# A change to a kernel

A Trainium2 kernel in raw Bass. Each change is traced through the code before it is run; then its result is given, and at the end why.

## The inputs

From the reference program:

~~~python
D_MODEL = 2048
BATCH = 1
SEQ = 256
DEPTH = 1
CHUNK = 64
QUERY_BLOCK = 128
SB_HEADS = 8
SB_HEAD_DIM = 128
MLA_HEADS = 8
MLA_NOPE_DIM = 128
MLA_ROPE_DIM = 64
MLA_V_DIM = 128
MLA_Q_RANK = 768
MLA_KV_RANK = 512
N_BRANCHES = 2
D_FF = -(-8 * D_MODEL // (3 * 256)) * 256
ROPE_THETA = 10000.0
NORM_EPS = 1e-6
NEG_INF = -1e30
SB_WIDTH = SB_HEADS * SB_HEAD_DIM
MLA_QK_DIM = MLA_NOPE_DIM + MLA_ROPE_DIM
IN_WIDTHS = [SB_WIDTH, SB_WIDTH, SB_WIDTH, MLA_Q_RANK, MLA_KV_RANK, MLA_ROPE_DIM, N_BRANCHES * D_MODEL]
D_IN = int(sum(IN_WIDTHS))
IN_OFFSETS = [int(o) for o in np.cumsum(IN_WIDTHS)[:-1]]
DEPTH_2 = 2
GRID_W = 64
N_MIXERS = 2
BLOCK_Q = 128
CHUNK_2 = 128
RMS_EPS = 1e-6
LN_EPS = 1e-5
A_HEADS = 16
A_KV_HEADS = 4
A_HEAD_DIM = D_MODEL // A_HEADS
A_GROUP = A_HEADS // A_KV_HEADS
A_WIDTH = A_HEADS * A_HEAD_DIM
A_KV_WIDTH = A_KV_HEADS * A_HEAD_DIM
A_IN = 2 * A_WIDTH + 2 * A_KV_WIDTH
R_HEADS = 8
R_QK_DIM = D_MODEL // R_HEADS
R_V_DIM = 2 * R_QK_DIM
def setup_inputs(seed=0):
    out = dict(first_inputs(seed))
    for name, value in second_inputs(seed + 1).items():
        if name != "x":
            out[name + "_2"] = value
    return out
def setup_inputs(seed=0):
    import zlib
    import numpy as np
    out = dict(_drawn_inputs(seed))
    spreads = {}
    factors = {'q_norm': 2.935, 'attn_q_gain_2': 8.0, 'attn_k_gain_2': 8.0}
    for name, (base, spread) in spreads.items():
        noise = np.random.default_rng([zlib.crc32(name.encode()), seed]).standard_normal(out[name].shape)
        drawn = base * np.exp(spread * noise) if base else spread * noise
        out[name] = __import__('jax').numpy.asarray(drawn.astype(out[name].dtype))
    for name, factor in factors.items():
        out[name] = (out[name] * factor).astype(out[name].dtype)
    return out
~~~

## The kernel

This version passes the check below. Parts that the changes do not touch are left out, as marked.

~~~python
from contextlib import ExitStack
import numpy as np
import concourse.bass as bass
from concourse import mybir
F32, F32R, I32 = mybir.dt.float32, mybir.dt.float32r, mybir.dt.int32
ALU = mybir.AluOpType
ACT = mybir.ActivationFunctionType
AX = mybir.AxisListType
ds = bass.ds
P = 128
T = 2
TOK = T * P
D = 2048
DK = D // P
SB_H, HD = 8, 128
MLA_H, ROPE, QK_DIM = 8, 64, 192
# ... lines 17 to 20 left out
EPS, LN_EPS = 1e-6, 1e-5
ALPHA = (2.0 * 2) ** 0.25
BIG = -1e30
RSQRT_SEED = float(0x5F3759DF)
ROUND = 12582912.0
PI_F = 3.1415925
R = 4
UE = 1024
CW = 512
UNITS = {}
_n = 0
for _name, _u in [("qkv", 6 * 8), ("lat", 3 * 8), ("uq", 4 * 3), ("ukv", 4 * 2), ("gate", 8 * 8), ("mix", 4 * 8),
                  ("out", 2 * DK), ("up", 11 * 16), ("down", 2 * D_FF // P), ("aqkv", 6 * 8), ("ag", 4 * 8),
                  ("aout", 2 * DK), ("ret", 4 * 48), ("rout", 2 * 32)]:
# ... lines 35 to 40 stand in the diff
    if not (isinstance(value, int) and value <= 0):
        eng.wait_ge(sem, value)
def repeat(eng, n, body, own=None, last=False):
    if own:
        own.enter()
    body(0)
    if own:
        own.measured()
    end = n - 1 if last else n
    if end > 1:
        with eng.Fori(1, end) as i:
            if own:
                own.at(i)
            body(i)
    if last:
        if own:
            own.at(n - 1)
        body(n - 1)
    if own:
        own.leave(n)
class Own:
    def __init__(self, eng, sem):
        self.eng, self.sem = eng, sem
        self.base, self.k, self.i, self.per = 0, 0, 0, 0
# ... lines 65 to 70 stand in the diff
        self.mark(instruction)
        self.wait()
    def enter(self):
        self.base, self.k, self.i, self.per = self.base + self.k, 0, 0, 0
    def measured(self):
        self.per = self.k
# ... lines 77 to 81 left out
        self.base, self.k, self.i, self.per = self.base + n * self.per, 0, 0, 0
def slot_of(base, i, per):
    return base % R, base // R + i * (per // R), base + i * per
def build(nc, x, xT, positions, g_pre, w_in, b_gate, g_lat, w_uq, w_ukv, w_o_sb, w_o_mla, w_out, g_post_mix,
# ... lines 86 to 88 left out
    gates_dram = nc.dram_tensor("gates_scratch", (TOK, 2 * D), F32, kind="Internal").ap()
    with ExitStack() as ctx:
# ... lines 91 to 99 left out
        def put(name, shape, dt):
            t = place(name, shape, dt, top[0])
            n = 4
            for s in shape[1:]:
                n *= s
            top[0] += -(-n // 32) * 32
            return t
        raw = put("raw", [P, R, UE], F32)
        whi = put("whi", [P, R, UE], F32R)
        wlo = put("wlo", [P, R, UE], F32R)
        xh = put("xh", [P, DK, TOK], F32R)
        xl = put("xl", [P, DK, TOK], F32R)
        s0 = put("s0", [P, T, CW], F32)
        s1 = put("s1", [P, T, CW], F32)
        ident = put("ident", [P, P], F32)
# ... lines 115 to 120 left out
        gffn_c = put("gffn_c", [P, DK], F32)
# ... lines 122 to 125 left out
        rlat = put("rlat", [P, 4], F32)
        r2 = put("r2", [P, 2], F32)
        ssum = put("ssum", [P, 16], F32)
        rs_v = put("rs_v", [P, 16], F32)
        rs_y = put("rs_y", [P, 16], F32)
# ... lines 131 to 136 stand in the diff
        stats = put("stats", [P, 2, 4, 6], F32)
        mv = put("mv", [P, 2, 2], F32)
        lg = put("lg", [P, 16], F32)
        h0 = top[0]
        h = place("h", [P, T, D], F32, h0)
# ... lines 142 to 157 left out
        W = h0 + 86 * K
# ... lines 159 to 183 left out
        gbc1 = place("gbc1", [P, D], F32, W)
        tmp1 = place("tmp1", [P, D], F32, W + 8 * K)
# ... lines 186 to 188 left out
        gbc2 = place("gbc2", [P, D], F32, h0 + 64 * K)
        tmp2 = place("tmp2", [P, D], F32, h0 + 72 * K)
# ... lines 191 to 207 left out
        lng1 = place("lng1", [P, 2, D], F32, h0 + 64 * K)
# ... lines 209 to 222 left out
        lng2 = place("lng2", [P, 2, D], F32, h0 + 32 * K)
        acc = ctx.enter_context(nc.psum_tensor("acc", [P, 2, T, CW], F32))
        aux = ctx.enter_context(nc.psum_tensor("aux", [P, 4, CW], F32))
        banks = [acc[:, 0, 0], acc[:, 0, 1], acc[:, 1, 0], acc[:, 1, 1], aux[:, 0], aux[:, 1], aux[:, 2], aux[:, 3]]
        whole = [acc[:].rearrange("p a b c -> p (a b c)"), aux[:].rearrange("p a c -> p (a c)")]
        names = {}
        def sem(name):
            if name not in names:
                names[name] = ctx.enter_context(nc.semaphore(name))
            return names[name]
        landed = [sem(f"weights_landed{s}") for s in range(R)]
        hi_done, lo_done, used = sem("hi_done"), sem("lo_done"), sem("unit_used")
        consts, act_own, dve_own = sem("consts"), sem("act_own"), sem("dve_own")
        block = ctx.enter_context(nc.Block())
        @block.sync
        def _(sp):
            def load(base, i, per, src, width):
                slot, turn, n = slot_of(base, i, per)
                at_least(sp, lo_done, n - R + 1)
                if width == UE:
                    dst = raw[:, slot]
                else:
                    dst = raw[:, slot, 0:2 * width].rearrange("p (k n) -> p k n", k=2)
                sp.dma_start(dst, src).then_inc(landed[slot], 16)
            def chunk(base, i, per, w, units, col, width=CW, row0=0):
                for u in range(units):
                    src = w[row0 + u * 2 * P:row0 + (u + 1) * 2 * P, ds(col, width)].rearrange("(k p) n -> p k n", p=P)
                    load(base + u, i, per, src, width)
            def rows(name, n_kt, w):
                def body(i):
# ... lines 253 to 272 left out
            def up(i):
# ... lines 274 to 278 left out
            repeat(sp, 4, lambda i: chunk(UNITS["ag"], i, 8, a_w_in, 8, i * CW + 3072))
            rows("aout", DK, a_w_out)
            def ret(i):
                cols = [i * CW, i * CW + 2048, i * 1024 + 4096, i * 1024 + 4608, i * 1024 + 8192, i * 1024 + 8704]
                for c, col in enumerate(cols):
# ... lines 284 to 290 stand in the diff
                for dst, src in pairs:
                    pool.dma_start(dst, src).then_inc(sem(name), 16)
            bring("x_in", [(xT_raw[:], xT.rearrange("(k p) t -> p k t", p=P)), (gpre_c[:], g_pre),
                           (x_tok[:], x.rearrange("(t p) n -> p t n", p=P))])
            bring("consts", [(ident[:], c_ident), (gffn_c[:], g_ffn), (glat_c[:], g_lat),
                             (pos_i[:], positions), (invf[:], c_invf.partition_broadcast(P))])
            bring("masks", [(s1[:, 0, 0:P], c_ntri), (s1[:, 0, P:2 * P], c_nones), (s1[:, 1, 0:384], c_mask_sb),
                            (s0[:, 0], c_mask_mla)])
# ... lines 299 to 313 stand in the diff
                              (dist[:, 1], c_dist_b.rearrange("(t p) n -> p t n", p=P)),
# ... lines 315 to 323 stand in the diff
                pe.matmul(dst, lh, rh, start=start, stop=False, skip_group_check=True)
                pe.matmul(dst, lh, rl, start=False, stop=False, skip_group_check=True)
                return pe.matmul(dst, ll, rh, start=False, stop=stop, skip_group_check=True)
            def unit(base, i, per, pair, kt0, n_kt, sh=xh, sl=xl, width=CW):
                slot, turn, n = slot_of(base, i, per)
                pe.wait_ge(lo_done, n + 1)
                for k in range(2):
                    for t in range(T):
                        tok = slice(t * P, (t + 1) * P)
# ... lines 333 to 335 left out
                last.then_inc(used, 1)
# ... lines 337 to 342 left out
            def rows(name, n_kt, sh, sl):
                def body(i):
                    for k in range(2):
                        pe.wait_ge(sem(name + "_stage"), i * 2 + k + 1)
                        for half in range(2):
                            slot, turn, n = slot_of(UNITS[name] + 2 * k + half, i, 4)
                            pe.wait_ge(lo_done, n + 1)
                            for c in range(2):
                                for t in range(T):
                                    tok = slice(t * P, (t + 1) * P)
                                    cols = slice(c * CW, (c + 1) * CW)
                                    last = three(banks[4 * t + 2 * half + c], sh[:, k, tok], sl[:, k, tok],
# ... lines 355 to 361 stand in the diff
                pe.wait_ge(sem(name + "_evA"), c + 1)
                pe.wait_ge(sem(name + "_evD"), c + 1)
                at_least(pe, sem(name + "_cpA"), c)
# ... lines 365 to 493 left out
            def mla_logits(n, hh):
                pe.wait_ge(sem("mla_stage"), n + 1)
                at_least(pe, sem("mla_exp"), n)
                half = slice(hh * ROPE, (hh + 1) * ROPE)
                s = aux[:, 0]
                pe.matmul(s, ident_r[:], mask_mla[:], start=True, stop=False, skip_group_check=True)
                for t in range(T):
                    tok, cols = slice(t * P, (t + 1) * P), slice(t * TOK, (t + 1) * TOK)
# ... lines 502 to 539 left out
            def mix(i):
                at_least(pe, sem("mix_dve"), i)
                for u in range(8):
                    unit(UNITS["mix"] + u, i, 8, u // 4, 2 * u, 8, yTh, yTl)
                    if u == 3 and not (isinstance(i, int) and i == 0):
                        mix_turn(i - 1)
            repeat(pe, 4, mix)
            mix_turn(3)
# ... lines 548 to 571 stand in the diff
                    if u == 3 and not (isinstance(i, int) and i == 0):
                        up_turn(i - 1)
            repeat(pe, 11, up)
            up_turn(10)
# ... lines 576 to 584 stand in the diff
                at_least(pe, sem("a_cpD"), c)
                turn_blocks(s1, 4).then_inc(sem("a_ctr"), 1)
            def a_q(i):
# ... lines 588 to 594 stand in the diff
            repeat(pe, 2, a_q)
            for c in range(4, 6):
                pe.wait_ge(sem("a_evA"), c - 1)
# ... lines 598 to 606 left out
            def ag_logits(n, e):
                pe.wait_ge(sem("ag_q"), n + 1)
                at_least(pe, sem("ag_exp"), n - 1)
                for t in range(T):
                    tok = slice(t * P, (t + 1) * P)
# ... lines 612 to 622 left out
            def ag_values(n, e):
                pe.wait_ge(sem("ag_pl"), n + 1)
                at_least(pe, sem("ag_o"), n)
                for t in range(T):
                    tok = slice(t * P, (t + 1) * P)
# ... lines 628 to 631 left out
            def ag_turn(j):
                pe.wait_ge(sem("ag_gated"), j + 1)
                pe.wait_ge(sem("ag_exp"), j * 4 + 4)
                turn_blocks(s1, 4).then_inc(sem("ag_ctr"), 1)
# ... lines 636 to 649 left out
                ag_values(i * 4 + 3, 3)
            repeat(pe, 4, ag)
            ag_turn(3)
# ... lines 653 to 661 stand in the diff
                turn_blocks(s1, 4).then_inc(sem("r_ctr"), 1)
            def r_scores(n, hh):
                pe.wait_ge(sem("r_qlo"), n - hh * 0 + 0 if False else n)
                for jt in range(T):
                    keys = slice(jt * P, (jt + 1) * P)
# ... lines 667 to 671 left out
            def r_out(i, hh):
                pe.wait_ge(sem("r_pl"), i * 2 + hh + 1)
                pe.wait_ge(sem("r_evD"), i * 6 + hh + 3)
                for t in range(T):
                    tok = slice(t * P, (t + 1) * P)
# ... lines 677 to 682 left out
                turn_blocks(s0, 4).then_inc(sem("r_gtr"), 1)
            def ret(i):
                first = isinstance(i, int) and i == 0
# ... lines 686 to 692 stand in the diff
                        if c == 1 and u == 4:
                            at_least(pe, sem("r_gcpA"), i * 2)
                            at_least(pe, sem("r_gcpD"), i * 2)
# ... lines 696 to 716 left out
        def _(act):
            own = Own(act, act_own)
            A = nc.scalar.activation
            def split(base, i, per):
                slot, turn, n = slot_of(base + R, i, per)
                if isinstance(n, int) and n >= N_UNITS:
                    return
                act.wait_ge(landed[slot], 16 * (turn + 1))
                at_least(act, used, n - R + 1)
                A(whi[:, slot], raw[:, slot], ACT.Copy).then_inc(hi_done, 1)
            def rows(name, n_kt, src, sh):
                base = UNITS[name]
                def stage(kt, k):
                    at_least(act, used, base + 2 * kt - 2)
                    A(sh[:, k], src[:, kt] if isinstance(kt, int) else src[:, ds(kt, 1)].squeeze(1),
                      ACT.Copy).then_inc(sem(name + "_sthi"), 1)
# ... lines 733 to 745 stand in the diff
            for k in range(DK):
                A(xh[:, k], xT_raw[:, k], ACT.Copy, scale=gpre_c[:, k:k + 1]).then_inc(sem("x_hi"), 1)
            for t in range(T):
                own.step(A(whole[1], x_tok[:, t], ACT.Square, accum_out=ssum[:, t:t + 1]))
            act.wait_ge(consts, 80)
            A(ident_r[:], ident[:], ACT.Copy).then_inc(sem("act_stage"), 1)
# ... lines 752 to 760 left out
            def ev(name, c, pair, base, dst, scale, src=None):
                act.wait_ge(used, base)
                A(dst, acc[:, pair, 0] if src is None else src, ACT.Copy, scale=scale).then_inc(sem(name), 1)
            def cp(name, dst, src, c):
                act.wait_ge(sem(name + "_tr"), c + 1)
                A(dst, src, ACT.Copy).then_inc(sem(name + "_cpA"), 1)
            def flat(x_):
                return x_.rearrange("p a b -> p (a b)")
# ... lines 769 to 794 left out
            for b in range(10):
                act.wait_ge(sem("lat_tr"), b // 2 + 1)
                A(latTh[:, b], aux[:, b // 2 % 4, (b % 2) * TOK:(b % 2 + 1) * TOK], ACT.Copy,
                  scale=glat_c[:, b:b + 1]).then_inc(sem("lat_hi"), 1)
# ... lines 799 to 874 left out
            def mla_exp(n):
                act.wait_ge(sem("mla_max"), n + 1)
                for t in range(T):
                    last = A(mp[:, t], aux[:, 0, t * TOK:(t + 1) * TOK], ACT.Exp, bias=nmax[:, 0, t:t + 1],
                             accum_out=psum_[:, 0, t:t + 1])
# ... lines 880 to 903 left out
            def mix_cp(j):
                act.wait_ge(sem("mix_tr"), j + 1)
                A(flat(mixT[:, ds(j * 4, 2)]), aux[:, 0], ACT.Copy).then_inc(sem("mix_cpA"), 1)
            def mix(i):
                for u in range(8):
                    split(UNITS["mix"] + u, i, 8)
                    if u == 3:
                        at_least(act, sem("mix_dve"), i)
                        for b in range(2):
                            src = gates_dram[:, ds(i * CW + b * D, CW)].rearrange("(t p) n -> p t n", p=P)
                            act.dma_start(gt[:, b], src).then_inc(sem(f"gt_in{b}"), 16)
# ... lines 915 to 917 left out
            act.wait_ge(sem("gate_out"), 16 * 8)
            repeat(act, 4, mix)
            mix_cp(3)
# ... lines 921 to 941 stand in the diff
                A(flat(actT[:, ds(j * 4, 2)]), aux[:, 0], ACT.Copy).then_inc(sem("up_cpA"), 1)
            def up(i):
                for u in range(16):
                    split(UNITS["up"] + u, i, 16)
                    if u == 4 and not (isinstance(i, int) and i == 0):
                        up_cp(i - 1)
                    if u == 7:
                        act.wait_ge(used, i * 16 + UNITS["up"] + 8)
                        for t in range(T):
                            last = A(s0[:, t], acc[:, 0, t], ACT.Silu, scale=r2[:, t:t + 1])
                        last.then_inc(sem("up_act"), 1)
            repeat(act, 11, up)
            up_cp(10)
# ... lines 955 to 966 stand in the diff
                A(s0[:, 0], acc[:, pair, 0], ACT.Copy).then_inc(sem("a_evA"), 1)
            def a_sq(c):
                act.wait_ge(sem("a_evA"), c + 1)
                act.wait_ge(sem("a_evD"), c + 1)
                A(sqt[:], s0[:], ACT.Square).then_inc(sem("a_sq"), 1)
            def a_cp(c):
                act.wait_ge(sem("a_ctr"), c + 1)
                A(flat(aqT[:, ds(c * 4, 2)]), aux[:, 0], ACT.Copy).then_inc(sem("a_cpA"), 1)
# ... lines 975 to 1014 left out
            def ag(i):
# ... lines 1016 to 1030 left out
                act.wait_ge(used, i * 8 + UNITS["ag"] + 8)
                A(s0[:], acc[:, 0], ACT.Silu).then_inc(sem("ag_silu"), 1)
            repeat(act, 4, ag)
            ag_cp(3)
# ... lines 1035 to 1041 stand in the diff
            A(lg[:], lg[:], ACT.Ln, scale=-1.0, bias=1.0).then_inc(sem("act_stage"), 1)
            def r_ev(i, c):
                act.wait_ge(used, i * 48 + 8 * (c + 1) + UNITS["ret"])
                if c == 0:
                    A(s0[:, 0], acc[:, 0, 0], ACT.Copy).then_inc(sem("r_evA"), 1)
                elif c == 1:
                    at_least(act, sem("r_rot"), i * 2 + 1)
                    A(s0[:, 0], acc[:, 1, 0], ACT.Copy, scale=R_QK ** -0.5).then_inc(sem("r_evA"), 1)
                elif c < 4:
                    at_least(act, sem("r_o"), i * 2 + c - 4 + 0 if not (isinstance(i, int) and i == 0) else 0)
                    A(rvh[:, c - 2], acc[:, c % 2], ACT.Copy).then_inc(sem("r_evA"), 1)
                else:
                    if c == 5:
                        act.wait_ge(sem("r_gtr"), i * 2 + 1)
                    A(s0[:], acc[:, c % 2], ACT.Silu).then_inc(sem("r_evA"), 1)
            def r_qhi(n, which):
                act.wait_ge(sem("r_ctr"), n + 1)
                for b in range(2):
                    A(flat(rqh[:, which, 2 * b:2 * b + 2]), aux[:, b], ACT.Copy).then_inc(sem("r_qhi"), 1)
# ... lines 1061 to 1069 left out
            def ret(i):
                first = isinstance(i, int) and i == 0
# ... lines 1072 to 1095 left out
        def _(dve):
            own = Own(dve, dve_own)
            V = nc.vector
            def f32(x_):
                return x_.bitcast(F32)
            def flat(x_):
                return x_.rearrange("p a b -> p (a b)")
            def at(t_, n):
                return t_[:, n] if isinstance(n, int) else t_[:, ds(n, 1)].squeeze(1)
            def split(base, i, per):
                slot, turn, n = slot_of(base + R, i, per)
                if isinstance(n, int) and n >= N_UNITS:
                    return
                dve.wait_ge(hi_done, n + 1)
                at_least(dve, used, n - R + 1)
                V.tensor_tensor(wlo[:, slot], raw[:, slot], f32(whi[:, slot]), ALU.subtract).then_inc(lo_done, 1)
            def rows(name, n_kt, src, sh, sl):
                base = UNITS[name]
                def stage(kt, k):
                    dve.wait_ge(sem(name + "_sthi"), kt + 1)
                    at_least(dve, used, base + 2 * kt - 2)
                    V.tensor_tensor(sl[:, k], at(src, kt), f32(sh[:, k]), ALU.subtract).then_inc(sem(name + "_stage"), 1)
# ... lines 1118 to 1130 stand in the diff
                own.step(V.tensor_scalar(y.bitcast(I32), ti, -1.0, RSQRT_SEED, ALU.mult, ALU.add))
                for _ in range(3):
# ... lines 1133 to 1138 stand in the diff
                dve.wait_ge(sem("x_hi"), k + 1)
                V.scalar_tensor_tensor(xl[:, k], xT_raw[:, k], gpre_c[:, k:k + 1], f32(xh[:, k]),
                                       ALU.mult, ALU.subtract).then_inc(sem("x_split"), 1)
# ... lines 1142 to 1144 left out
            V.tensor_copy(r1[:], rs_y[:, 0:2]).then_inc(sem("dve_stage"), 1)
# ... lines 1146 to 1149 left out
            own.wait()
# ... lines 1151 to 1163 left out
            for half in range(2):
                cols = slice(half * 32, half * 32 + 32)
# ... lines 1166 to 1172 left out
                dve.wait_ge(sem(name + "_tr"), c + 1)
# ... lines 1174 to 1322 left out
            V.tensor_copy(mark[:], rs_y[:, 0:1]).then_inc(sem("dve_stage"), 1)
            def mix_cp(j):
                dve.wait_ge(sem("mix_tr"), j + 1)
                V.tensor_copy(flat(mixT[:, ds(j * 4 + 2, 2)]), aux[:, 1]).then_inc(sem("mix_cpD"), 1)
            def mix(i):
# ... lines 1328 to 1333 left out
                dve.wait_ge(used, i * 8 + UNITS["mix"] + 8)
# ... lines 1335 to 1338 left out
                own.wait()
                V.tensor_tensor(s0[:], s0[:], s1[:], ALU.add).then_inc(sem("mix_dve"), 1)
            repeat(dve, 4, mix, own)
            mix_cp(3)
# ... lines 1343 to 1364 stand in the diff
            def up_cp(j):
                dve.wait_ge(sem("up_tr"), j + 1)
                V.tensor_copy(flat(actT[:, ds(j * 4 + 2, 2)]), aux[:, 1]).then_inc(sem("up_cpD"), 1)
            def up(i):
# ... lines 1369 to 1372 left out
                dve.wait_ge(used, i * 16 + UNITS["up"] + 16)
# ... lines 1374 to 1377 left out
            repeat(dve, 11, up)
            up_cp(10)
            dve.wait_ge(sem("up_cpA"), 11)
# ... lines 1381 to 1393 stand in the diff
                own.mark(V.tensor_tensor(cgs[:, 2 * w], ctab[:, 0], gain.broadcast_to([P, T, HD]), ALU.mult))
                for q in range(4):
                    other = q ^ 1
                    own.mark(V.tensor_tensor(cgs[:, 2 * w + 1, :, 32 * q:32 * q + 32], ctab[:, 1, :, 32 * q:32 * q + 32],
                                             gain[:, :, 32 * other:32 * other + 32].broadcast_to([P, T, 32]), ALU.mult))
            own.wait()
            def a_ev(c, pair, done):
                dve.wait_ge(used, done)
                V.tensor_copy(s0[:, 1], acc[:, pair, 1]).then_inc(sem("a_evD"), 1)
            def heads_rotate(dst, tmp, src, cos, sin, heads, quarter):
# ... lines 1404 to 1412 left out
                own.wait()
# ... lines 1414 to 1480 left out
            def ag(i):
# ... lines 1482 to 1502 left out
                V.tensor_tensor(s1[:], s0[:], obuf[:], ALU.mult).then_inc(sem("ag_gated"), 1)
            repeat(dve, 4, ag)
            ag_cp(3)
            V.tensor_copy(mark[:], rs_y[:, 0:1]).then_inc(sem("dve_stage"), 1)
# ... lines 1507 to 1528 stand in the diff
                dve.wait_ge(used, i * 48 + 8 * (c + 1) + UNITS["ret"])
                if c == 0:
                    at_least(dve, sem("r_gtr"), i * 2)
                    V.tensor_copy(s0[:, 1], acc[:, 0, 1]).then_inc(sem("r_evD"), 1)
                elif c == 1:
                    V.tensor_scalar(s0[:, 1], acc[:, 1, 1], R_QK ** -0.5, None, ALU.mult).then_inc(sem("r_evD"), 1)
                elif c < 4:
                    dve.wait_ge(sem("r_evA"), i * 6 + c + 1)
                    V.tensor_tensor(rvl[:, c - 2], acc[:, c % 2], f32(rvh[:, c - 2]), ALU.subtract).then_inc(sem("r_evD"), 1)
# ... lines 1538 to 1585 left out
            def ret(i):
                first = isinstance(i, int) and i == 0
# ... lines 1588 to 1619 left out
            repeat(dve, 4, ret, own)
            r_gcp(7)
            V.tensor_copy(mark[:], rs_y[:, 0:1]).then_inc(sem("dve_stage"), 1)
            dve.wait_ge(sem("r_gcpA"), 8)
# ... lines 1624 to 1630 stand in the diff
    mask_sb = np.zeros((P, 3 * P), f)
    mask_sb[:, 0:P] = np.where(j >= q, BIG, 0)
    mask_sb[:, 2 * P:] = np.where(j >= q, BIG, 0)
# ... lines 1634 to 1637 left out
    half = ROPE // 2
# ... lines 1639 to 1683 left out
~~~

## The check

Each version is built for the chip and then run in the instruction-level simulator with its race detector on. The run must end, and the outputs must be finite and agree with the reference within bounds. A version can fail by a data race, a semaphore race, a deadlock, NaN or inf, wrong values, a read of memory that it has not written, or a refusal by the build. The simulator fills memory that was never written with NaN and refuses most reads of bytes that still belong to an earlier tile.

## Change 1, to the kernel above

~~~diff
--- before.py
+++ after.py
@@ -35,6 +35,7 @@
     UNITS[_name] = _n
     _n += _u
 N_UNITS = _n
+BANKED = {"out": 0, "down": 7, "aout": 14, "rout": 21}
 DVE_STAGE = {name: i + 1 for i, name in enumerate(('r1', 'ang', 'krot_done', 'rlat', 'mla_end', 'r2', 'attn_end', 'ret_end'))}
 ACT_STAGE = {name: i + 1 for i, name in enumerate(('ss_x', 'sines', 'ss_lat', 'kr_hi', 'lg'))}
 def at_least(eng, sem, value):
@@ -65,6 +66,9 @@
     def mark(self, instruction):
         instruction.then_inc(self.sem, 1)
         self.k += 1
+    def now(self):
+        assert not self.per
+        return self.base + self.k
     def wait(self):
         at_least(self.eng, self.sem, self.base + self.i * self.per + self.k)
     def step(self, instruction):
@@ -131,6 +135,7 @@
         rs_t = put("rs_t", [P, 16], F32)
         mark = put("mark", [P, 1], F32)
         rs_i = put("rs_i", [P, 16], I32)
+        rs_h = put("rs_h", [P, 16], F32)
         nmax = put("nmax", [P, 4, 2], F32)
         psum_ = put("psum_", [P, 4, 2], F32)
         prec = put("prec", [P, 4, 2], F32)
@@ -284,7 +289,11 @@
                     chunk(UNITS["ret"] + 8 * c, i, 48, r_w_in, 8, col)
             repeat(sp, 4, ret)
             rows("rout", 32, r_w_out)
-            sp.wait_ge(sem("stored"), 16 * T)
+            for n in range(4 * T):
+                t, cols = n // 4, slice(n % 4 * CW, (n % 4 + 1) * CW)
+                sp.wait_ge(sem("result"), n + 1)
+                sp.dma_start(out[t * P:(t + 1) * P, cols], h[:, t, cols]).then_inc(sem("stored"), 16)
+            sp.wait_ge(sem("stored"), 16 * 4 * T)
         @block.gpsimd
         def _(pool):
             def bring(name, pairs):
@@ -299,15 +308,22 @@
             pool.wait_ge(sem("dve_stage"), DVE_STAGE["mla_end"])
             pool.dma_start(h[:], x.rearrange("(t p) n -> p t n", p=P)).then_inc(sem("x_again"), 16)
             bring("gains_in", [(gbc1[:], g_post_mix.partition_broadcast(P))])
-            pool.wait_ge(sem("mixer_done"), 1)
+            def lo_between(phase):
+                for u in range(4):
+                    slot, turn, n = slot_of(UNITS[phase] + u, 0, R)
+                    pool.wait_ge(hi_done, n + 1)
+                    nc.gpsimd.tensor_tensor(wlo[:, slot], raw[:, slot], whi[:, slot].bitcast(F32),
+                                            ALU.subtract).then_inc(lo_done, 1)
+            lo_between("up")
             bring("gains_in", [(gbc2[:], g_post_ffn.partition_broadcast(P))])
-            pool.wait_ge(sem("ffn_done"), 1)
+            lo_between("aqkv")
             bring("tables_in", [(gtab[:, 0], a_q_gain.partition_broadcast(P)), (gtab[:, 1], a_k_gain.partition_broadcast(P)),
                               (ctab[:, 0], c_cos_a.rearrange("(t p) n -> p t n", p=P)),
                               (ctab[:, 1], c_sin_a.rearrange("(t p) n -> p t n", p=P))])
             pool.wait_ge(sem("dve_stage"), DVE_STAGE["attn_end"])
             bring("gains_in", [(lng1[:, 0], ln_gain[0].partition_broadcast(P)), (lng1[:, 1], ln_bias[0].partition_broadcast(P))])
-            pool.wait_ge(sem("attn_done"), 1)
+            lo_between("ret")
+            pool.wait_ge(sem("attn_done"), 5)
             bring("tables_in", [(rcs[:, 0], c_cos_r.rearrange("(t p) n -> p t n", p=P)),
                               (rcs[:, 1], c_sin_r.rearrange("(t p) n -> p t n", p=P)),
                               (dist[:, 0], c_dist_f.rearrange("(t p) n -> p t n", p=P)),
@@ -315,9 +331,6 @@
                               (lg[:], r_decay.partition_broadcast(P))])
             pool.wait_ge(sem("dve_stage"), DVE_STAGE["ret_end"])
             bring("gains_in", [(lng2[:, 0], ln_gain[1].partition_broadcast(P)), (lng2[:, 1], ln_bias[1].partition_broadcast(P))])
-            for t in range(T):
-                pool.wait_ge(sem("result"), t + 1)
-                pool.dma_start(out[t * P:(t + 1) * P, :], h[:, t]).then_inc(sem("stored"), 16)
         @block.tensor
         def _(pe):
             def three(dst, lh, ll, rh, rl, start, stop):
@@ -355,7 +368,26 @@
                                                  whi[:, slot, cols], wlo[:, slot, cols],
                                                  start=isinstance(i, int) and i == 0 and k == 0, stop=False)
                             last.then_inc(used, 1)
-                repeat(pe, n_kt // 2, body)
+                repeat(pe, n_kt // 2 - 1, body)
+                base, i = UNITS[name] + 2 * n_kt - 4, n_kt // 2 - 1
+                for t in range(T):
+                    tok = slice(t * P, (t + 1) * P)
+                    for half in range(2):
+                        for c in range(2):
+                            cols = slice(c * CW, (c + 1) * CW)
+                            for k in range(2):
+                                slot, turn, n = slot_of(base + 2 * k + half, 0, 4)
+                                if t == 0 and c == 0:
+                                    pe.wait_ge(sem(name + "_stage"), i * 2 + k + 1)
+                                    pe.wait_ge(lo_done, n + 1)
+                                last = three(banks[4 * t + 2 * half + c], sh[:, k, tok], sl[:, k, tok],
+                                             whi[:, slot, cols], wlo[:, slot, cols], start=False, stop=False)
+                                if t == 1 and c == 1 and k == 0:
+                                    last.then_inc(used, half + 1)
+                            if 4 * t + 2 * half + c < 7:
+                                last.then_inc(sem("bank_done"), 1)
+                            else:
+                                last.then_inc(used, 1)
             pe.wait_ge(consts, 16 * 5)
             pe.wait_ge(sem("x_split"), DK)
             def turned(name, c):
@@ -548,24 +580,43 @@
             pe.wait_ge(sem("mix_cpA"), 4)
             pe.wait_ge(sem("mix_cpD"), 4)
             rows("out", DK, osh1, osl1)
-            def turn_all(src, name):
-                for b in range(8):
-                    for k in range(2):
-                        for t in range(T):
-                            last = pe.transpose(banks[b][:, k * TOK + t * P:k * TOK + (t + 1) * P],
-                                                h[:, t, (2 * b + k) * P:(2 * b + k + 1) * P], ident[:])
-                    last.then_inc(sem(name), 1)
-            pe.wait_ge(sem("mixer_done"), 2)
-            turn_all(h, "ffn_tr")
-            pe.wait_ge(sem("ffn_xlo"), DK)
+            def turn_tile(t, done, name):
+                for b in range(4):
+                    pe.wait_ge(sem(done), 4 * t + b + 1)
+                    for j in range(4):
+                        last = pe.transpose(banks[4 * t + b][:, j * P:(j + 1) * P],
+                                            h[:, t, (4 * b + j) * P:(4 * b + j + 1) * P], ident[:])
+                    last.then_inc(sem(name + "_tr"), 1)
+            def first_units(name, phase, done):
+                turn_tile(0, done, name)
+                for t in range(T):
+                    if t == 1:
+                        turn_tile(1, done, name)
+                    tok = slice(t * P, (t + 1) * P)
+                    for u in range(4):
+                        slot, turn, n = slot_of(UNITS[phase] + u, 0, 4)
+                        if t == 0:
+                            pe.wait_ge(lo_done, n + 1)
+                        if u % 2 == 0:
+                            pe.wait_ge(sem(name + "_xlo"), 4 * t + u // 2 + 1)
+                        for k in range(2):
+                            last = three(acc[:, 0, t], xh[:, 2 * u + k, tok], xl[:, 2 * u + k, tok],
+                                         whi[:, slot, k * CW:(k + 1) * CW], wlo[:, slot, k * CW:(k + 1) * CW],
+                                         start=u == 0 and k == 0, stop=False)
+                        if t == 1:
+                            last.then_inc(used, 1)
             def up_turn(j):
                 pe.wait_ge(sem("up_dve"), j + 1)
                 at_least(pe, sem("up_cpA"), j)
                 at_least(pe, sem("up_cpD"), j)
                 turn_blocks(s0, 4).then_inc(sem("up_tr"), 1)
+            first_units("ffn", "up", "mixer_done")
             def up(i):
+                first = isinstance(i, int) and i == 0
                 at_least(pe, sem("up_act"), i)
-                for u in range(16):
+                for u in range(4 if first else 0, 16):
+                    if first and u in (4, 6):
+                        pe.wait_ge(sem("ffn_xlo"), u // 2 + 5)
                     if u == 8:
                         at_least(pe, sem("up_dve"), i)
                     unit(UNITS["up"] + u, i, 16, u // 8, 2 * (u % 8), 99)
@@ -576,9 +627,7 @@
             pe.wait_ge(sem("up_cpA"), 11)
             pe.wait_ge(sem("up_cpD"), 11)
             rows("down", 44, osh2, osl2)
-            pe.wait_ge(sem("ffn_done"), 2)
-            turn_all(h, "a_tr")
-            pe.wait_ge(sem("a_xlo"), 8)
+            first_units("a", "aqkv", "ffn_done")
             def a_turn(c):
                 pe.wait_ge(sem("a_rot"), c + 1)
                 at_least(pe, sem("a_cpA"), c)
@@ -588,7 +637,10 @@
                 for c in range(2):
                     at_least(pe, sem("a_evA"), i * 2 + c - 1)
                     at_least(pe, sem("a_evD"), i * 2 + c - 1)
-                    for u in range(8):
+                    first = isinstance(i, int) and i == 0 and c == 0
+                    for u in range(4 if first else 0, 8):
+                        if first and u in (4, 6):
+                            pe.wait_ge(sem("a_xlo"), u // 2 + 5)
                         unit(UNITS["aqkv"] + 8 * c + u, i, 16, c, 2 * u, 99)
                         if u == 7 and not (isinstance(i, int) and i == 0 and c == 0):
                             a_turn(i * 2 + c - 1)
@@ -653,9 +705,7 @@
             pe.wait_ge(sem("ag_cpA"), 4)
             pe.wait_ge(sem("ag_cpD"), 4)
             rows("aout", DK, osh3, osl3)
-            pe.wait_ge(sem("attn_done"), 2)
-            turn_all(h, "r_tr")
-            pe.wait_ge(sem("r_xlo"), 8)
+            first_units("r", "ret", "attn_done")
             def r_turn(n):
                 pe.wait_ge(sem("r_rot"), n + 1)
                 at_least(pe, sem("r_qlo"), 2 * n)
@@ -686,7 +736,9 @@
                 for c in range(6):
                     at_least(pe, sem("r_evA"), i * 6 + c - 1)
                     at_least(pe, sem("r_evD"), i * 6 + c - 1)
-                    for u in range(8):
+                    for u in range(4 if first and c == 0 else 0, 8):
+                        if first and c == 0 and u in (4, 6):
+                            pe.wait_ge(sem("r_xlo"), u // 2 + 5)
                         unit(UNITS["ret"] + 8 * c + u, i, 48, c % 2, 2 * u, 99)
                         if c == 0 and u == 3 and not first:
                             r_gturn(i - 1, 1)
@@ -733,13 +785,11 @@
                 stage(0, 0)
                 stage(1, 1)
                 def body(i):
-                    final = isinstance(i, int) and i == n_kt // 2 - 1
                     for k in range(2):
                         for half in range(2):
                             split(base + 2 * k + half, i, 4)
-                        if not final:
-                            stage(i * 2 + k + 2, k)
-                repeat(act, n_kt // 2, body, last=True)
+                        stage(i * 2 + k + 2, k)
+                repeat(act, n_kt // 2 - 1, body)
             for s in range(R):
                 split(s - R, 0, R)
             act.wait_ge(sem("x_in"), 48)
@@ -921,21 +971,46 @@
             act.wait_ge(sem("mix_cpA"), 4)
             act.wait_ge(sem("mix_cpD"), 4)
             rows("out", DK, mixT, osh1)
-            def squares_of_banks(done):
-                act.wait_ge(used, done)
-                for t in range(T):
-                    A(xh_as_f32(t), whole[t], ACT.Square, accum_out=ssum[:, t:t + 1]).then_inc(sem("ss_banks"), 1)
-            def xh_as_f32(t):
-                return xl[:, 8 * t:8 * t + 8].rearrange("p a b -> p (a b)")
-            squares_of_banks(UNITS["up"])
+            def bank_ready(name, end, b):
+                if b < 7:
+                    act.wait_ge(sem("bank_done"), BANKED[name] + b + 1)
+                else:
+                    act.wait_ge(used, end)
+            def squares(name, end, b):
+                bank_ready(name, end, b)
+                if b >= 4:
+                    act.wait_ge(sem("ss_banks"), BANKED[name] // 7 * 8 + b - 3)
+                A((s0, s1)[b % 4 // 2][:, b % 2], banks[b], ACT.Square,
+                  accum_out=ssum[:, b:b + 1]).then_inc(sem("ss_banks"), 1)
+            def hi_of_tile(name, t, b, gain=None):
+                act.wait_ge(sem(name + "_tr"), 4 * t + b + 1)
+                src, dst = banks[4 * t + b], xh[:, 4 * b:4 * b + 4, t * P:(t + 1) * P]
+                if gain is None:
+                    last = A(dst, src.rearrange("p (k n) -> p k n", k=4), ACT.Copy)
+                else:
+                    for k in range(4):
+                        last = A(dst[:, k], src[:, k * P:(k + 1) * P], ACT.Copy, scale=gain[:, 4 * b + k:4 * b + k + 1])
+                last.then_inc(sem(name + "_xhi"), 1)
+            def between(product, name, phase, gain=None, normed=True):
+                for b in range(8 if normed else 0):
+                    squares(product, UNITS[phase], b)
+                    if b == 5:
+                        split(UNITS[phase] - R, 0, R)
+                if not normed:
+                    split(UNITS[phase] - R, 0, R)
+                for b in range(4):
+                    hi_of_tile(name, 0, b, gain)
+                    if b < 3:
+                        split(UNITS[phase] - R + b + 1, 0, R)
+                for b in range(4):
+                    hi_of_tile(name, 1, b, gain)
+            between("out", "ffn", "up", gffn_c)
             for t in range(T):
-                act.wait_ge(sem("mixer_done"), t + 1)
-                A(xh_as_f32(t), h[:, t], ACT.Square, accum_out=ssum[:, 4 + t:5 + t]).then_inc(sem("ss_ffn"), 1)
-            for b in range(8):
-                act.wait_ge(sem("ffn_tr"), b + 1)
-                for k in range(2):
-                    A(xh[:, 2 * b + k], banks[b][:, k * TOK:(k + 1) * TOK], ACT.Copy,
-                      scale=gffn_c[:, 2 * b + k:2 * b + k + 1]).then_inc(sem("ffn_xhi"), 1)
+                act.wait_ge(sem("mixer_done"), 4 * t + 4)
+                act.wait_ge(sem("ss_banks"), 8 + 2 * t)
+                for half in range(2):
+                    A((s0, s1)[half][:].rearrange("p a b -> p (a b)"), h[:, t, half * 1024:(half + 1) * 1024], ACT.Square,
+                      accum_out=ssum[:, 8 + 2 * t + half:9 + 2 * t + half]).then_inc(sem("ss_ffn"), 1)
             act.wait_ge(sem("dve_stage"), DVE_STAGE["r2"])
             def up_cp(j):
                 act.wait_ge(sem("up_tr"), j + 1)
@@ -955,12 +1030,7 @@
             act.wait_ge(sem("up_cpA"), 11)
             act.wait_ge(sem("up_cpD"), 11)
             rows("down", 44, actT, osh2)
-            squares_of_banks(UNITS["aqkv"])
-            def hi_of_banks(name):
-                for b in range(8):
-                    act.wait_ge(sem(name + "_tr"), b + 1)
-                    A(flat(xh[:, 2 * b:2 * b + 2]), banks[b], ACT.Copy).then_inc(sem(name + "_xhi"), 1)
-            hi_of_banks("a")
+            between("down", "a", "aqkv")
             def a_ev(c, pair, done):
                 act.wait_ge(used, done)
                 at_least(act, sem("a_rot"), c)
@@ -1035,7 +1105,7 @@
             act.wait_ge(sem("ag_cpA"), 4)
             act.wait_ge(sem("ag_cpD"), 4)
             rows("aout", DK, agT, osh3)
-            hi_of_banks("r")
+            between("aout", "r", "ret", normed=False)
             act.wait_ge(sem("tables_in"), 144)
             own.step(A(lg[:], lg[:], ACT.Exp, scale=-float(np.log(2.0))))
             act.wait_ge(act_own, own.base + own.k)
@@ -1118,13 +1188,11 @@
                 stage(0, 0)
                 stage(1, 1)
                 def body(i):
-                    final = isinstance(i, int) and i == n_kt // 2 - 1
                     for k in range(2):
                         for half in range(2):
                             split(base + 2 * k + half, i, 4)
-                        if not final:
-                            stage(i * 2 + k + 2, k)
-                repeat(dve, n_kt // 2, body, last=True)
+                        stage(i * 2 + k + 2, k)
+                repeat(dve, n_kt // 2 - 1, body)
             def rsqrt(n):
                 v, y, t_, ti = rs_v[:, 0:n], rs_y[:, 0:n], rs_t[:, 0:n], rs_i[:, 0:n]
                 own.step(V.tensor_scalar(ti, v.bitcast(I32), 1, None, ALU.logical_shift_right))
@@ -1133,6 +1201,20 @@
                     own.step(V.tensor_tensor(t_, y, y, ALU.mult))
                     own.step(V.scalar_tensor_tensor(t_, t_, -0.5, v, ALU.mult, ALU.mult))
                     own.step(V.scalar_tensor_tensor(y, t_, 1.5, y, ALU.add, ALU.mult))
+            def rsqrt_one(c, meanwhile):
+                v, y, t_, ti, vh = (x_[:, c:c + 1] for x_ in (rs_v, rs_y, rs_t, rs_i, rs_h))
+                own.mark(V.tensor_scalar(ti, v.bitcast(I32), 1, None, ALU.logical_shift_right))
+                own.step(V.tensor_scalar(vh, v, -0.5, None, ALU.mult))
+                seeded = V.tensor_scalar(y.bitcast(I32), ti, -1.0, RSQRT_SEED, ALU.mult, ALU.add)
+                for n in range(3):
+                    own.mark(seeded if n == 0 else V.scalar_tensor_tensor(y, t_, 1.5, y, ALU.add, ALU.mult))
+                    ready = own.now()
+                    meanwhile(n)
+                    dve.wait_ge(dve_own, ready)
+                    own.step(V.scalar_tensor_tensor(t_, y, vh, y, ALU.mult, ALU.mult))
+                own.mark(V.scalar_tensor_tensor(y, t_, 1.5, y, ALU.add, ALU.mult))
+                meanwhile(3)
+                own.wait()
             for s in range(R):
                 split(s - R, 0, R)
             for k in range(DK):
@@ -1343,22 +1425,50 @@
             dve.wait_ge(sem("mix_cpA"), 4)
             dve.wait_ge(sem("mix_cpD"), 4)
             rows("out", DK, mixT, osh1, osl1)
-            def add_normed(n_before, gain, tmp, done):
-                for t in range(T):
-                    dve.wait_ge(sem("ss_banks"), n_before + t + 1)
-                    own.step(V.tensor_scalar(rs_v[:, 0:1], ssum[:, t:t + 1], 1.0 / D, EPS, ALU.mult, ALU.add))
-                    rsqrt(1)
-                    own.step(V.scalar_tensor_tensor(tmp[:], whole[t], rs_y[:, 0:1], gain[:], ALU.mult, ALU.mult))
-                    V.tensor_tensor(h[:, t], h[:, t], tmp[:], ALU.add).then_inc(sem(done), 1)
+            def bank_ready(name, end, b):
+                if b < 7:
+                    dve.wait_ge(sem("bank_done"), BANKED[name] + b + 1)
+                else:
+                    dve.wait_ge(used, end)
+            def lo_of_tile(name, t, b, gain=None):
+                dve.wait_ge(sem(name + "_xhi"), 4 * t + b + 1)
+                src, tok = banks[4 * t + b], slice(t * P, (t + 1) * P)
+                if gain is None:
+                    last = V.tensor_tensor(xl[:, 4 * b:4 * b + 4, tok], src.rearrange("p (k n) -> p k n", k=4),
+                                           f32(xh[:, 4 * b:4 * b + 4, tok]), ALU.subtract)
+                else:
+                    for k in range(4):
+                        kt = 4 * b + k
+                        last = V.scalar_tensor_tensor(xl[:, kt, tok], src[:, k * P:(k + 1) * P], gain[:, kt:kt + 1],
+                                                      f32(xh[:, kt, tok]), ALU.mult, ALU.subtract)
+                last.then_inc(sem(name + "_xlo"), 1)
+            def add_normed(n_before, name, gain_row, tmp, done, gain=None):
+                def cols(x_, b):
+                    return x_[:, b * CW:(b + 1) * CW]
+                for t in range(T):
+                    for b in range(4):
+                        dve.wait_ge(sem("ss_banks"), n_before + 4 * t + b + 1)
+                        if t == 1:
+                            dve.wait_ge(sem(done), b + 1)
+                        own.mark(V.tensor_tensor(cols(tmp, b), banks[4 * t + b], cols(gain_row, b), ALU.mult))
+                        if t == 1 and b:
+                            lo_of_tile(name, 0, b - 1, gain)
+                    if t == 1:
+                        lo_of_tile(name, 0, 3, gain)
+                    own.step(V.tensor_reduce(rs_t[:, 8 + t:9 + t], ssum[:, 4 * t:4 * t + 4], AX.X, ALU.add))
+                    own.step(V.tensor_scalar(rs_v[:, t:t + 1], rs_t[:, 8 + t:9 + t], 1.0 / D, EPS, ALU.mult, ALU.add))
+                    rsqrt_one(t, lambda b: None)
+                    for b in range(4):
+                        V.scalar_tensor_tensor(cols(h[:, t], b), cols(tmp, b), rs_y[:, t:t + 1], cols(h[:, t], b),
+                                               ALU.mult, ALU.add).then_inc(sem(done), 1)
+                for b in range(4):
+                    lo_of_tile(name, 1, b, gain)
             dve.wait_ge(sem("x_again"), 16)
             dve.wait_ge(sem("gains_in"), 16)
-            add_normed(0, gbc1, tmp1, "mixer_done")
-            for b in range(DK):
-                dve.wait_ge(sem("ffn_xhi"), b // 2 * 2 + 2)
-                dve.wait_ge(sem("ss_ffn"), 2)
-                V.scalar_tensor_tensor(xl[:, b], banks[b // 2][:, (b % 2) * TOK:(b % 2 + 1) * TOK], gffn_c[:, b:b + 1],
-                                       f32(xh[:, b]), ALU.mult, ALU.subtract).then_inc(sem("ffn_xlo"), 1)
-            own.step(V.tensor_scalar(rs_v[:, 0:2], ssum[:, 4:6], 1.0 / D, EPS, ALU.mult, ALU.add))
+            add_normed(0, "ffn", gbc1, tmp1, "mixer_done", gffn_c)
+            dve.wait_ge(sem("ss_ffn"), 4)
+            own.step(V.tensor_tensor(ssum[:, 0:2], ssum[:, 8:12:2], ssum[:, 9:13:2], ALU.add))
+            own.step(V.tensor_scalar(rs_v[:, 0:2], ssum[:, 0:2], 1.0 / D, EPS, ALU.mult, ALU.add))
             rsqrt(2)
             own.step(V.tensor_copy(r2[:], rs_y[:, 0:2]))
             V.tensor_copy(mark[:], rs_y[:, 0:1]).then_inc(sem("dve_stage"), 1)
@@ -1381,13 +1491,7 @@
             dve.wait_ge(sem("up_cpD"), 11)
             rows("down", 44, actT, osh2, osl2)
             dve.wait_ge(sem("gains_in"), 32)
-            add_normed(2, gbc2, tmp2, "ffn_done")
-            def lo_of_banks(name):
-                for b in range(8):
-                    dve.wait_ge(sem(name + "_xhi"), b + 1)
-                    V.tensor_tensor(flat(xl[:, 2 * b:2 * b + 2]), banks[b], f32(flat(xh[:, 2 * b:2 * b + 2])),
-                                    ALU.subtract).then_inc(sem(name + "_xlo"), 1)
-            lo_of_banks("a")
+            add_normed(8, "a", gbc2, tmp2, "ffn_done")
             dve.wait_ge(sem("tables_in"), 64)
             for w in range(2):
                 gain = gtab[:, w:w + 1]
@@ -1507,22 +1611,36 @@
             dve.wait_ge(sem("ag_cpA"), 4)
             dve.wait_ge(sem("ag_cpD"), 4)
             rows("aout", DK, agT, osh3, osl3)
-            def add_layer_norm(done_units, tab, done):
-                dve.wait_ge(used, done_units)
-                for t in range(T):
-                    own.step(V.scalar_tensor_tensor(h[:, t], h[:, t], float(ALPHA), whole[t], ALU.mult, ALU.add))
+            def add_layer_norm(product, end, tab, done, name=None):
+                def cols(x_, b):
+                    return x_[:, b * CW:(b + 1) * CW]
+                def added(t, b):
+                    bank_ready(product, end, 4 * t + b)
+                    own.mark(V.scalar_tensor_tensor(cols(h[:, t], b), cols(h[:, t], b), float(ALPHA), banks[4 * t + b],
+                                                    ALU.mult, ALU.add))
+                    return own.now()
+                for t in range(T):
                     for b in range(4):
-                        own.mark(V.bn_stats(stats[:, 0, b], h[:, t, b * CW:(b + 1) * CW]))
+                        ready = added(t, b)
+                        if t == 1 and b and name:
+                            lo_of_tile(name, 0, b - 1)
+                        dve.wait_ge(dve_own, ready)
+                        own.mark(V.bn_stats(stats[:, t, b], cols(h[:, t], b)))
+                    if t == 1 and name:
+                        lo_of_tile(name, 0, 3)
                     own.wait()
-                    own.step(V.bn_aggr(mv[:, 0], stats[:, 0].rearrange("p a b -> p (a b)")))
-                    own.step(V.tensor_scalar(rs_v[:, 0:1], mv[:, 0, 1:2], LN_EPS, None, ALU.add))
-                    rsqrt(1)
-                    own.step(V.tensor_scalar(h[:, t], h[:, t], mv[:, 0, 0:1], rs_y[:, 0:1], ALU.subtract, ALU.mult))
-                    own.step(V.tensor_tensor(h[:, t], h[:, t], tab[:, 0], ALU.mult))
-                    V.tensor_tensor(h[:, t], h[:, t], tab[:, 1], ALU.add).then_inc(sem(done), 1)
+                    own.step(V.bn_aggr(mv[:, t], stats[:, t].rearrange("p a b -> p (a b)")))
+                    own.step(V.tensor_scalar(rs_v[:, t:t + 1], mv[:, t, 1:2], LN_EPS, None, ALU.add))
+                    rsqrt_one(t, lambda b: own.mark(V.scalar_tensor_tensor(
+                        cols(h[:, t], b), cols(h[:, t], b), mv[:, t, 0:1], cols(tab[:, 0], b), ALU.subtract, ALU.mult)))
+                    for b in range(4):
+                        V.scalar_tensor_tensor(cols(h[:, t], b), cols(h[:, t], b), rs_y[:, t:t + 1], cols(tab[:, 1], b),
+                                               ALU.mult, ALU.add).then_inc(sem(done), 1)
+                if name:
+                    for b in range(4):
+                        lo_of_tile(name, 1, b)
             dve.wait_ge(sem("gains_in"), 64)
-            add_layer_norm(UNITS["ret"], lng1, "attn_done")
-            lo_of_banks("r")
+            add_layer_norm("aout", UNITS["ret"], lng1, "attn_done", "r")
             dve.wait_ge(sem("tables_in"), 144)
             dve.wait_ge(sem("act_stage"), ACT_STAGE["lg"])
             def r_ev(i, c):
@@ -1624,7 +1742,7 @@
             dve.wait_ge(sem("r_gcpD"), 8)
             rows("rout", 32, rgT, osh4, osl4)
             dve.wait_ge(sem("gains_in"), 96)
-            add_layer_norm(N_UNITS, lng2, "result")
+            add_layer_norm("rout", N_UNITS, lng2, "result")
 def constants():
     f = np.float32
     j, q = np.arange(P)[:, None], np.arange(P)[None, :]
~~~

### Trace

1. Hunks in diff order.
- `BANKED`: first `bank_done` count per product: 0, 7, 14, 21. `Own.now`: returns `base + k`. `rs_h`: new [P,16] buffer.
- sync: eight stores of `h`, gated by `result`, replace Pool's two.
- Pool: `lo_between` computes `wlo` for the first four units of up, aqkv and ret, and increments `lo_done`.
- PE `rows`: the last trip is reordered bank by bank and increments `bank_done` and `used`. `turn_tile` and `first_units` replace `turn_all`; `up`, `a_q` and `ret` skip their first four units.
- ACT: `rows` is one trip shorter. `squares`, `hi_of_tile` and `between` are new, and the `ss_ffn` loop is rewritten over `s0`/`s1` and `ssum[:, 8:12]`.
- DVE: `rows` is shorter. `rsqrt_one` works on one column, and `lo_of_tile`, `add_normed` and `add_layer_norm` work per 512-column block.

2. Unit numbers. The table gives out 188, up 220, down 396, aqkv 484, ret 596, rout 788 and N_UNITS 852, all multiples of 4. For "out", `n_kt` is 16, so the body runs 7 trips. DVE splits n = 188+4+4i+2k+half, last 219. Stages reach kt = 6*2+1+2 = 15. Nothing is missing at the end of the product, and units 220..223 are left to ACT and Pool.

3. Does PE's last trip keep `used` honest? base = 188+32-4 = 216. At t=1, half=0, c=1, k=0, `last.then_inc(used, half + 1)` makes 217, after the final read of unit 216. At half=1, c=1, k=0 it adds 2, making 219, after units 217 and 218. Bank 7 adds 1, making 220. Banks 0..6 give `bank_done` 1..7. The Trainium skill states that MATMULs complete in program order, so each count means what its waiters need.

An increment of 2 sits beside that skill's quick-reference statement that compute semaphores increment by 1. Whether the builder objects is not settled by the printed lines, so a small doubt stays.

4. Can Pool's `lo_done` increments mix with DVE's? Pool waits `hi_done` 221. ACT's split of n=220 has `at_least(act, used, n - R + 1)`, which is 217. PE reaches 217 only after its t=0 waits for `lo_done` 220, so DVE's are all in. DVE's next split, n=224, waits `used` 221, which `first_units` raises after waiting for all four Pool results. Two engines increment the semaphore, but in a fixed order. The Pool operands `raw`, `whi` and `wlo` are all SBUF, which GpSimd may access.

5. Banks after "out". ACT squares bank b after `bank_ready`, and DVE multiplies bank b after `ss_banks` b+1, so they do not meet on one bank. `turn_tile(0)` waits `mixer_done` b+1, which follows all DVE reads of banks 0..3. `first_units` starts bank 0 only after `ffn_xlo` 1, when `lo_of_tile(0, 0)` has read it, and bank 1 after `ffn_xlo` 5. In `up(0)`, u=4 waits 7 and u=6 waits 8; kt 8 and 12 lie in blocks 2 and 3 of tile 1, so the counts match. Pair 1 (banks 2, 3) starts at u=8, after tile 0 has been fully read.

6. Does ACT's order block anything in `between("out", "ffn", "up", gffn_c)`? Squares 0..5, then split 220 (needs `used` 217, reached at bank 5), then squares 6 and 7; bank 7 waits `used` 220. For b ≥ 4 the wait is `ss_banks` 0+b-3: b=4 needs 1 and b=7 needs 4, all available. `ss_banks` ends at 8. The `hi_of_tile` calls then follow `ffn_tr` 1..8, fed by `mixer_done` 1..8 from DVE, which itself waits `ss_banks` up to 8 and `ffn_xhi`. DVE's tile 0 `lo_of_tile` comes during t=1; ACT's tile 0 hi needs only `mixer_done` 1..4 from t=0. No cycle here.

7. Then the `ss_ffn` loop. The lines are `act.wait_ge(sem("mixer_done"), 4 * t + 4)` and `act.wait_ge(sem("ss_banks"), 8 + 2 * t)`. At t=0 they need 4 and 8, both reached. The two squares increment `ss_ffn`, to 2. At t=1 they need `mixer_done` 8, reached, and `ss_banks` 10. Who takes `ss_banks` from 8 to 10? The only printed increment is in `squares`, on ACT, called by `between`. The next such call is `between("down", "a", "aqkv")`, later on the same ACT stream, behind this wait.

8. Could a left-out line have added two earlier? The passing code counted `ss_banks` from 0 (`add_normed(0, ...)` waiting 1 and 2, then `add_normed(2, ...)`), with only its two squares per product. The new code counts 0 and then 8. There is no room for extra increments, and the changed lines add none. The wait at 10 is never met.

9. Consequence. ACT stops before the t=1 squares, so `ss_ffn` stays at 2. DVE stops at `dve.wait_ge(sem("ss_ffn"), 4)` and never issues the "r2" stage. ACT would also have needed `r2` before the up phase. PE can finish units up to the supply of `wlo`: DVE's splits for n=224 onward come after its blocked wait, so `lo_done` stops at 224 and PE waits for 225. sync waits for `lo_done` too. Every engine ends up waiting.

10. Remaining places. `rsqrt_one`: `seeded` is issued after the step on `ti`; each `ready` covers `y`, and `t_` is stepped, so the dependencies hold. `rs_h` is written by the `vh` step before being read. Pool's gbc2 load, which lost its `mixer_done` wait, follows `hi_done` 224, whose ACT splits follow `ffn_tr` and so `mixer_done`. The sync stores total 8*16 = 128 = `16 * 4 * T`, with `result` counted 1..8. The `add_layer_norm` waits on `bank_done` 15..21 and 22..28 agree with `BANKED`.

11. Weighing. The unmet count of step 7 holds on every schedule and comes in the first norm after the mixer. The increment by 2 on `used` is the only earlier doubt, a build matter. No race was found before the stop. The forecast is a hang, with ACT waiting for `ss_banks` 10 while it stands at 8.

Verdict before the run: it deadlocks (chance of passing: 3 in 100).

### Result

The version deadlocked.

~~~text
DeadlockException: Deadlock detected!
simulate(): machine quiescent with 60 timeline(s) still parked — deadlock:
  core 0 I-12224: parked on SemWait { wait: SyncWait { sync_type: semaphore, id: 227, ant_name: Some("ss_ffn"), wait_mode: sem_ge_imm, wait_value: Some(4), wait_reg: None }, receive_overhead_ns: 7 }
  core 0 I-1766: parked on SemWait { wait: SyncWait { sync_type: semaphore, id: 104, ant_name: Some("hi_done"), wait_mode: sem_ge_imm, wait_value: Some(485), wait_reg: None }, receive_overhead_ns: 35 }
[cut]
~~~

## Trying a fix

Step 7 found it. The parked `ss_ffn` wait for 4 is DVE's, two above the 2 that ACT posts at t=0; the `hi_done` wait for 485 fits Pool's `lo_between("aqkv")`. The rest is cut. The t=1 squares rewrite `s0`/`s1`, so they must wait for `ss_ffn` 2.

~~~diff
--- before.py
+++ after.py
@@ -1008,5 +1008,6 @@
             for t in range(T):
                 act.wait_ge(sem("mixer_done"), 4 * t + 4)
-                act.wait_ge(sem("ss_banks"), 8 + 2 * t)
+                act.wait_ge(sem("ss_banks"), 8)
+                at_least(act, sem("ss_ffn"), 2 * t)
                 for half in range(2):
                     A((s0, s1)[half][:].rearrange("p a b -> p (a b)"), h[:, t, half * 1024:(half + 1) * 1024], ACT.Square,
~~~

At t=0 `ss_banks` 8 covers the bank squares' writes to `s0` and `s1`; at t=1 `ss_ffn` 2 covers the two t=0 squares. ACT then posts 4 and DVE can reach "r2". The later increments follow the wait, and `ss_banks` still ends this product at 8, which `add_normed(8, ...)` expects. The first stop hid the later norms, the early table loads and the final stores; a race over left-out placements there is the main remaining risk. Chance of passing: 84 in 100.

The patched version passed the check.

The run confirms that the first norm after the mixer now gets past its t=1 squares and that the whole simulated program ends with correct values; the patched version was not run on a chip. The patch cures the fault: the wait for 10 is gone, and the order that the t=1 squares need on `s0` and `s1` is kept. Repeating `ss_banks` 8 at t=1 adds nothing. The run tested all hunks together, so none is proven alone.

## Why change 1 failed

The rule comes from the code: a wait needs enough increments that do not themselves sit behind it. In step 7 the next `squares` calls sit behind the wait on ACT's own stream.

Before the change, the tile squares wrote separate halves of `xl`, one per `t`, and so did not overwrite each other. Their order after the bank squares came through `mixer_done`, since DVE had waited on `ss_banks` first. Moving the scratch to `s0` and `s1` made t=1 reuse what t=0 wrote.

A chip would hang too, since the Trainium skill's page on debugging hangs lists unsatisfiable semaphore waits as a cause; not run there.

The trace in hindsight. The forecast was right and by the real cause. Step 7 decided it, and step 9 agrees with the parked DVE wait.

Step 10 speaks of "the step on `ti`", but that instruction is only marked; the step that follows it, on `vh`, waits for both, so `seeded` is still ordered.

Step 8 argued from the passing code's counts about lines left out; the parked `ss_ffn` wait and the patched version's pass support it. Step 3's doubt about `then_inc(used, half + 1)` is settled for the builder and the simulator: the patched version leaves that line alone and passes.

To carry over. When a change gives a wait a new count, or changes what raises its semaphore, add up, over every stream, the increments that can be made without passing that wait. Where the wait guards the reuse of a scratch buffer, check that the count it names is reached only after the last uses of the scratch, directly or through a chain of other waits.
